# Rebalancing the Q/K normalisation of the attention phase: squares moved from ScalarE to GpSimd, K scaling moved from GpSimd to VectorE

A Trainium2 kernel in raw Bass, reviewed for correctness before it was run.

## The reference

~~~python
import math
import jax
import jax.numpy as jnp
from jax import lax
import numpy as np
D_MODEL = 1024
BATCH = 1
SEQ = 512
DEPTH = 2
N_HEADS = 8
Q_LORA = 256
KV_LORA = 128
QK_NOPE = 64
QK_ROPE = 32
QK_DIM = QK_NOPE + QK_ROPE
V_DIM = 64
ATTN_WIDTH = N_HEADS * V_DIM
ROPE_THETA = 10000.0
Q_BLOCK = 128
D_SSM = 512
GROUP_CH = 16
N_GROUPS = D_SSM // GROUP_CH
STATE = 64
DT_MIN = 0.001
DT_MAX = 0.1
D_FF = ((8 * D_MODEL + 3 * 256 - 1) // (3 * 256)) * 256
IN_COLS = Q_LORA + KV_LORA + QK_ROPE + D_SSM + 2 * D_MODEL
EPS = 1e-6
kernel_name = "mla_s5_gated_hybrid_encoder"
def _rmsnorm(x, g):
    xf = x.astype(jnp.float32)
    y = xf * lax.rsqrt(jnp.mean(xf * xf, axis=-1, keepdims=True) + EPS)
    return (y * g.astype(jnp.float32)).astype(x.dtype)
def _rope(x, cos, sin):
    half = x.shape[-1] // 2
    x1, x2 = x[..., :half], x[..., half:]
    c = cos[None, :, None, :].astype(x.dtype)
    s = sin[None, :, None, :].astype(x.dtype)
    return jnp.concatenate([x1 * c - x2 * s, x2 * c + x1 * s], axis=-1)
def _mla(cq, ckv, k_rope, cos, sin, q_lat_g, w_uq, kv_lat_g, w_uk, w_uv, q_norm_g, k_norm_g):
    bsz, seq, _ = cq.shape
    cq = _rmsnorm(cq, q_lat_g)
    ckv = _rmsnorm(ckv, kv_lat_g)
    q = (cq @ w_uq).reshape(bsz, seq, N_HEADS, QK_DIM)
    k_nope = (ckv @ w_uk).reshape(bsz, seq, N_HEADS, QK_NOPE)
    v = (ckv @ w_uv).reshape(bsz, seq, N_HEADS, V_DIM)
    k_r = jnp.broadcast_to(k_rope[:, :, None, :], (bsz, seq, N_HEADS, QK_ROPE))
    k = jnp.concatenate([k_nope, k_r], axis=-1)
    q = _rmsnorm(q, q_norm_g)
    k = _rmsnorm(k, k_norm_g)
    q = jnp.concatenate([q[..., :QK_NOPE], _rope(q[..., QK_NOPE:], cos, sin)], axis=-1)
    k = jnp.concatenate([k[..., :QK_NOPE], _rope(k[..., QK_NOPE:], cos, sin)], axis=-1)
    scale = 1.0 / math.sqrt(QK_DIM)
    n_blk = seq // Q_BLOCK
    qb = q.reshape(bsz, n_blk, Q_BLOCK, N_HEADS, QK_DIM).transpose(1, 0, 2, 3, 4)
    def attend(qi):
        s = jnp.einsum('bqhd,bkhd->bhqk', qi, k, preferred_element_type=jnp.float32) * scale
        p = jax.nn.softmax(s, axis=-1)
        return jnp.einsum('bhqk,bkhv->bqhv', p.astype(v.dtype), v)
    o = lax.map(attend, qb)
    return o.transpose(1, 0, 2, 3, 4).reshape(bsz, seq, ATTN_WIDTH)
def _scan_combine(left, right):
    a1, b1 = left
    a2, b2 = right
    return a1 * a2, a2 * b1 + b2
def _s5_bidir(u, lam_re, lam_im, log_dt, b_re, b_im, c_re, c_im, d_skip):
    bsz, seq, _ = u.shape
    uf = u.astype(jnp.float32)
    ug = uf.reshape(bsz, seq, N_GROUPS, GROUP_CH).astype(jnp.complex64)
    y = d_skip.astype(jnp.float32) * uf
    for direction in range(2):
        lam = lax.complex(lam_re[direction].astype(jnp.float32), lam_im[direction].astype(jnp.float32))
        dt = jnp.exp(log_dt[direction].astype(jnp.float32))[:, None]
        lam_bar = jnp.exp(lam * dt)
        bmat = lax.complex(b_re[direction].astype(jnp.float32), b_im[direction].astype(jnp.float32))
        b_bar = ((lam_bar - 1.0) / lam)[..., None] * bmat
        bu = jnp.einsum('bsgc,gpc->bsgp', ug, b_bar)
        a = jnp.broadcast_to(lam_bar[None, None], (1, seq, N_GROUPS, STATE))
        _, states = lax.associative_scan(_scan_combine, (a, bu), reverse=(direction == 1), axis=1)
        cmat = lax.complex(c_re[direction].astype(jnp.float32), c_im[direction].astype(jnp.float32))
        y = y + jnp.real(jnp.einsum('bsgp,gcp->bsgc', states, cmat)).reshape(bsz, seq, D_SSM)
    return y.astype(u.dtype)
def _swiglu(x, w_gate, w_up, w_down):
    return (jax.nn.silu(x @ w_gate) * (x @ w_up)) @ w_down
def setup_inputs(seed: int = 0) -> dict:
    key = jax.random.key(seed)
    ks = jax.random.split(key, 32)
    def nrm(k, shape, fan_in):
        return jax.random.normal(k, shape, jnp.float32) * (fan_in ** -0.5)
    def gain(k, shape):
        return 1.0 + 0.02 * jax.random.normal(k, shape, jnp.float32)
    L = DEPTH
    n_idx = jnp.arange(STATE, dtype=jnp.float32)
    lam_re = -0.5 + 0.01 * jax.random.normal(ks[15], (L, 2, N_GROUPS, STATE), jnp.float32)
    lam_im = math.pi * n_idx + 0.01 * jax.random.normal(ks[16], (L, 2, N_GROUPS, STATE), jnp.float32)
    log_dt = jax.random.uniform(ks[17], (L, 2, N_GROUPS), jnp.float32,
                                minval=math.log(DT_MIN), maxval=math.log(DT_MAX))
    return {
        "x": jax.random.normal(ks[0], (BATCH, SEQ, D_MODEL), jnp.float32),
        "norm1_g": gain(ks[1], (L, D_MODEL)),
        "w_in": nrm(ks[2], (L, D_MODEL, IN_COLS), D_MODEL),
        "q_lat_g": gain(ks[3], (L, Q_LORA)),
        "w_uq": nrm(ks[4], (L, Q_LORA, N_HEADS * QK_DIM), Q_LORA),
        "kv_lat_g": gain(ks[5], (L, KV_LORA)),
        "w_uk": nrm(ks[6], (L, KV_LORA, N_HEADS * QK_NOPE), KV_LORA),
        "w_uv": nrm(ks[7], (L, KV_LORA, N_HEADS * V_DIM), KV_LORA),
        "q_norm_g": gain(ks[8], (L, QK_DIM)),
        "k_norm_g": gain(ks[9], (L, QK_DIM)),
        "w_attn_up": nrm(ks[10], (L, ATTN_WIDTH, D_MODEL), ATTN_WIDTH),
        "ssm_lam_re": lam_re,
        "ssm_lam_im": lam_im,
        "ssm_log_dt": log_dt,
        "ssm_b_re": nrm(ks[11], (L, 2, N_GROUPS, STATE, GROUP_CH), 2 * GROUP_CH),
        "ssm_b_im": nrm(ks[12], (L, 2, N_GROUPS, STATE, GROUP_CH), 2 * GROUP_CH),
        "ssm_c_re": nrm(ks[13], (L, 2, N_GROUPS, GROUP_CH, STATE), 2 * STATE),
        "ssm_c_im": nrm(ks[14], (L, 2, N_GROUPS, GROUP_CH, STATE), 2 * STATE),
        "ssm_d": jax.random.normal(ks[18], (L, D_SSM), jnp.float32),
        "w_glu": nrm(ks[19], (L, D_SSM, 2 * D_MODEL), D_SSM),
        "w_o": nrm(ks[20], (L, D_MODEL, D_MODEL), D_MODEL),
        "norm2_g": gain(ks[21], (L, D_MODEL)),
        "w_ffn_gate": nrm(ks[22], (L, D_MODEL, D_FF), D_MODEL),
        "w_ffn_up": nrm(ks[23], (L, D_MODEL, D_FF), D_MODEL),
        "w_ffn_down": nrm(ks[24], (L, D_FF, D_MODEL), D_FF),
    }
def reference(x, norm1_g, w_in, q_lat_g, w_uq, kv_lat_g, w_uk, w_uv, q_norm_g, k_norm_g,
              w_attn_up, ssm_lam_re, ssm_lam_im, ssm_log_dt, ssm_b_re, ssm_b_im, ssm_c_re,
              ssm_c_im, ssm_d, w_glu, w_o, norm2_g, w_ffn_gate, w_ffn_up, w_ffn_down):
    seq = x.shape[1]
    inv_freq = 1.0 / (ROPE_THETA ** (jnp.arange(0, QK_ROPE, 2, dtype=jnp.float32) / QK_ROPE))
    ang = jnp.arange(seq, dtype=jnp.float32)[:, None] * inv_freq[None, :]
    cos, sin = jnp.cos(ang), jnp.sin(ang)
    o1 = Q_LORA
    o2 = o1 + KV_LORA
    o3 = o2 + QK_ROPE
    o4 = o3 + D_SSM
    o5 = o4 + D_MODEL
    for l in range(DEPTH):
        xn = _rmsnorm(x, norm1_g[l])
        proj = xn @ w_in[l]
        cq, ckv, k_rope = proj[..., :o1], proj[..., o1:o2], proj[..., o2:o3]
        u = proj[..., o3:o4]
        gate_a = jax.nn.sigmoid(proj[..., o4:o5])
        gate_b = jax.nn.sigmoid(proj[..., o5:])
        attn = _mla(cq, ckv, k_rope, cos, sin, q_lat_g[l], w_uq[l], kv_lat_g[l], w_uk[l],
                    w_uv[l], q_norm_g[l], k_norm_g[l])
        branch_a = attn @ w_attn_up[l]
        y = _s5_bidir(u, ssm_lam_re[l], ssm_lam_im[l], ssm_log_dt[l], ssm_b_re[l], ssm_b_im[l],
                      ssm_c_re[l], ssm_c_im[l], ssm_d[l])
        z = jax.nn.gelu(y) @ w_glu[l]
        branch_b = z[..., :D_MODEL] * jax.nn.sigmoid(z[..., D_MODEL:])
        x = x + (gate_a * branch_a + gate_b * branch_b) @ w_o[l]
        x = x + _swiglu(_rmsnorm(x, norm2_g[l]), w_ffn_gate[l], w_ffn_up[l], w_ffn_down[l])
    return x
_drawn_inputs = setup_inputs
def setup_inputs(seed=0):
    import zlib
    import numpy as np
    out = dict(_drawn_inputs(seed))
    spreads = {}
    factors = {'norm1_g': 7.756,
     'q_lat_g': 8.0,
     'kv_lat_g': 8.0,
     'q_norm_g': 8.0,
     'k_norm_g': 8.0,
     'ssm_lam_re': 8.0,
     'ssm_b_re': 3.269,
     'ssm_b_im': 3.287,
     'ssm_c_re': 3.261,
     'ssm_c_im': 3.247,
     'norm2_g': 2.679}
    for name, (base, spread) in spreads.items():
        noise = np.random.default_rng([zlib.crc32(name.encode()), seed]).standard_normal(out[name].shape)
        drawn = base * np.exp(spread * noise) if base else spread * noise
        out[name] = jnp.asarray(drawn.astype(out[name].dtype))
    for name, factor in factors.items():
        out[name] = (out[name] * factor).astype(out[name].dtype)
    return out
~~~

## The kernel before

This version passed the check below.

Parts that the change does not touch are left out, as marked.

~~~python
from contextlib import ExitStack
import numpy as np
import concourse.bass as bass
from concourse import mybir
ALU = mybir.AluOpType
ACT = mybir.ActivationFunctionType
AX = mybir.AxisListType
F32 = mybir.dt.float32
F32R = mybir.dt.float32r
P = 128
D_MODEL, SEQ, DEPTH = 1024, 512, 2
HEADS, QK, NOPE, ROPE, VD = 8, 96, 64, 32, 64
Q_LORA, KV_LORA = 256, 128
D_SSM, GCH, STATE = 512, 16, 64
D_FF = ((8 * D_MODEL + 3 * 256 - 1) // (3 * 256)) * 256
EPS = 1e-6
THETA = 10000.0
KT = D_MODEL // P
TT = SEQ // P
QC, LC = Q_LORA // P, (Q_LORA + KV_LORA) // P
LAT = Q_LORA + KV_LORA + ROPE
HALF = ROPE // 2
PAIRS = HEADS // 2
UNITS = 2 * TT
FB = D_FF // P
CHUNK = P // GCH
NCH = SEQ // CHUNK
BLOCKS = D_SSM // P
BG = P // GCH
PG = BG // 2
C8 = PG * 2
NPW = CHUNK + 1
KW = (2 * CHUNK - 1) * GCH
HC = D_MODEL // 2
S_U, S_LAT, S_GATE, S_ATT, S_UP, S_GLU, S_WO, S_FFN, S_DOWN = 0, 4, 8, 24, 28, 32, 40, 48, 92
SLABS = 116
RING = 4
STAGES = 2
AHEAD = 3
DOWN_SLABS = 12
C32 = BLOCKS * C8
PAR = 3 * C32 + 2 * C32 * GCH
DEEP = 3
QKV = 2 * (QK + NOPE + VD)
QKC = 2 * (QK + NOPE)
GCOLS = 2 * KT + LC
SM_SCALE = 1.0 / float(np.sqrt(QK))
MAGIC = 12582912.0
TWO_PI = 2 * np.pi
PI_A, PI_B = 6.28125, 0.00193500518798828125
PI_C = TWO_PI - PI_A - PI_B
PI_IN = 3.1415925
def build(nc, xT, stream, gcols, gqk, grows, dskip, params, cmat, rope, ident_in, out):
    with ExitStack() as ctx:
        def sem(name):
            return ctx.enter_context(nc.semaphore(name))
        def sb(name, shape, dt=F32):
            return ctx.enter_context(nc.sbuf_tensor(name, shape, dt))
        X = sb("X", [P, KT, SEQ])
# ... lines 60 to 65 left out
        gcol = sb("gcol", [P, GCOLS])
        gcol2 = sb("gcol2", [QK, 2])
        grow = sb("grow", [P, 2, ROPE])
        ctab = sb("ctab", [P, 4, TT, HALF])
        dsk = sb("dsk", [GCH, DEPTH * BLOCKS * BG])
        csb = sb("csb", [P, 2, TT, HALF])
        SS = sb("SS", [P, SEQ])
        RS = sb("RS", [P, SEQ])
        rscol = sb("rscol", [P, TT])
        lst = sb("lst", [P, 2, TT])
        kss = sb("kss", [P, TT])
        ast = sb("ast", [P, 2, TT * 2])
        mxs = sb("mxs", [P, DEEP])
        nmx = sb("nmx", [P, DEEP])
        psm = sb("psm", [P, DEEP])
        prc = sb("prc", [P, DEEP])
        KD = sb("KD", [GCH, BG * GCH])
        KR = sb("KR", [P, TT, ROPE])
# ... lines 84 to 87 left out
        ARENA = 109 * 1024
        ctx.enter_context(nc.sbuf_tensor("arena", [P, ARENA // 4 + 8], F32))
# ... lines 90 to 99 left out
        XGB = KT * SEQ * 4 * 2
# ... lines 101 to 114 left out
        LZ = r.take("LZ", [P, TT, LAT])
        U = r.take("U", [P, BG, NCH])
# ... lines 117 to 120 left out
        BB = r.take("BB", [P, 2, C32, GCH])
        BBb = r.take("BBb", [P, 2, C8, GCH])
        tmpp = r.take("tmpp", [P, 2, C8 // 2, P])
        BPI = r.take("BPI", [P, 2, C8, P])
# ... lines 125 to 128 left out
        CP = r.take("CP", [P, 2, C8, NPW * GCH])
        TR = r.take("TR", [P, 2, C8, NCH])
        decay = r.take("decay", [P, C8, NCH])
        S = r.take("S", [P, 2, C8, NCH])
        Toep = r.take("Toep", [P, BG, P])
        Kf = Region(work_at).take("Kf", [GCH, BG, KW])
        r2 = Region(in_at)
        RV = r2.take("RV", [P, 2, C8 * NCH])
        RT = r2.take("RT", [P, 2, C8 * NCH])
        Yb = Region(in_at).take("Yb", [NCH, CHUNK, P])
        Yt = SS
        r2 = Region(in_at)
        par = r2.take("par", [P, PAR])
        small = r2.take("small", [P, 26, C32])
        pwr = r2.take("pwr", [P, 2, C32, NPW])
        uT = Region(r.at - BG * P * 4).take("uT", [P, CHUNK, NCH])
        r = Region(XGB)
        qks = r.take("qks", [P, TT, 5 * VD])
        rt = r.take("rt", [P, 4, TT, 2, HALF])
        latTh = r.take("latTh", [P, LC, SEQ], F32R)
        latTl = r.take("latTl", [P, LC, SEQ], F32R)
        QW = r.take("QW", [P, TT, 2, QK])
        KW_ = r.take("KW_", [P, TT, 2, QK])
        vh = r.take("vh", [P, TT, P], F32R)
        vl = r.take("vl", [P, TT, P], F32R)
        qkTh = r.take("qkTh", [QK, 4, SEQ], F32R)
        qkTl = r.take("qkTl", [QK, 4, SEQ], F32R)
        prob = r.take("prob", [P, DEEP, SEQ])
        pTh = r.take("pTh", [P, 2, TT, 2 * P], F32R)
# ... lines 158 to 160 left out
        oTl = r.take("oTl", [P, PAIRS, SEQ], F32R)
        qkv = r.take("qkv", [P, TT, QKV])
        r = Region(XGB)
        yT = r.take("yT", [P, BLOCKS, CHUNK, NCH])
# ... lines 165 to 175 left out
        u_scr = nc.dram_tensor("u_scr", [BLOCKS, CHUNK, P, NCH], F32).ap()
        y_scr = nc.dram_tensor("y_scr", [BLOCKS, P, SEQ], F32).ap()
        ps = ctx.enter_context(nc.psum_tensor("ps", [P, 8, SEQ], F32))
# ... lines 179 to 211 left out
        cp_ready = sem("cp_ready")
        inT_ps = sem("inT_ps")
        inT_ready = sem("inT_ready")
        k_ps = sem("k_ps")
        k_copied = sem("k_copied")
        k_ready = sem("k_ready")
        toep_loaded = sem("toep_loaded")
        v_ps = sem("v_ps")
        s_ready = sem("s_ready")
        y_done = sem("y_done")
        y_copied = sem("y_copied")
        yt_ps = sem("yt_ps")
        yt_copied = sem("yt_copied")
        y_sent = sem("y_sent")
        y_loaded = sem("y_loaded")
        qkv_ps = sem("qkv_ps")
        qkv_copied = sem("qkv_copied")
        vh_ready = sem("vh_ready")
        v_ready = sem("v_ready")
        qk_sq = sem("qk_sq")
        qk_ss = sem("qk_ss")
        qk_rms = sem("qk_rms")
        qk_inv = sem("qk_inv")
        qk_ready = sem("qk_ready")
        qkT_ps = sem("qkT_ps")
        qkTh_ready = sem("qkTh_ready")
        qkT_ready = sem("qkT_ready")
        score_ps = sem("score_ps")
        max_ready = sem("max_ready")
        exp_ready = sem("exp_ready")
        prob_ready = sem("prob_ready")
        pT_ps = sem("pT_ps")
        pTh_ready = sem("pTh_ready")
        pT_ready = sem("pT_ready")
        pv_done = sem("pv_done")
        oh_ready = sem("oh_ready")
        o_ready = sem("o_ready")
        up_free = sem("up_free")
        gelu_ready = sem("gelu_ready")
        gy_ready = sem("gy_ready")
        sig_ready = sem("sig_ready")
        mix_ready = sem("mix_ready")
        xm_ready = sem("xm_ready")
        x2h_ready = sem("x2h_ready")
        x2_ready = sem("x2_ready")
        gn_ready = sem("gn_ready")
        silu_ready = sem("silu_ready")
# ... lines 259 to 265 left out
        TURN = ((0, 0), (2, 1), (1, 6), (3, 7))
# ... lines 267 to 282 left out
        def _(pool):
# ... lines 284 to 291 left out
            with pool.Fori(0, DEPTH) as l:
                for n in range(S_GATE):
                    remainder(SLABS * l + n, n % RING)
                def s5(b, more):
                    for j in range(4):
                        remainder(SLABS * l + S_GATE + 4 * b + j, j)
                        if more and j in (1, 2):
                            half = j - 1
                            if half == 0:
                                pool.wait_ge(inT_ps, BLOCKS * l + b + 2)
                                pool.sem_inc(pool_entered, 1)
                            c0 = C8 // 2 * half
                            sh = [P, C8 // 2, CHUNK, GCH]
                            cols = bass.ds(C8 * (b + 1) + c0, C8 // 2)
                            o = [BPI[:, r, c0:c0 + C8 // 2, :].rearrange("p c (s g) -> p c s g", g=GCH)
                                 for r in range(2)]
                            w = [pwi[:, r, cols, :][:, :, :, None].broadcast_to(sh) for r in range(2)]
                            a = [BB[:, r, cols, :][:, :, None, :].broadcast_to(sh) for r in range(2)]
                            t = [tmpp[:, r].rearrange("p c (s g) -> p c s g", g=GCH) for r in range(2)]
                            pool.tensor_tensor(o[0], a[0], w[0], ALU.mult)
                            pool.tensor_tensor(o[1], a[0], w[1], ALU.mult)
                            pool.tensor_tensor(t[0], a[1], w[1], ALU.mult)
                            pool.tensor_tensor(t[1], a[1], w[0], ALU.mult)
                            pool.drain()
                            pool.tensor_tensor(o[0], o[0], t[0], ALU.subtract)
                            pool.tensor_tensor(o[1], o[1], t[1], ALU.add).then_inc(bpi_ready, 1)
                            pool.drain()
                with pool.Fori(0, BLOCKS - 1) as b:
                    s5(b, True)
                s5(BLOCKS - 1, False)
                for j in range(PAIRS):
                    remainder(SLABS * l + S_ATT + j, j)
                def normed(n):
                    pool.wait_ge(qk_inv, n + 1)
                    pool.sem_inc(pool_entered, 1)
                    r2 = [ast[:, c, :].rearrange("p (t h) -> p t h", h=2) for c in range(2)]
                    pool.tensor_tensor(QW[:], qkv[:, :, 0:2 * QK].rearrange("p t (h q) -> p t h q", h=2),
                       r2[0][:, :, :, None].broadcast_to([P, TT, 2, QK]), ALU.mult)
                    pool.tensor_tensor(KW_[:, :, :, 0:NOPE], qkv[:, :, 2 * QK:QKC].rearrange("p t (h q) -> p t h q", h=2),
                       r2[1][:, :, :, None].broadcast_to([P, TT, 2, NOPE]), ALU.mult)
                    pool.tensor_tensor(KW_[:, :, :, NOPE:QK], KR[:, :, None, :].broadcast_to([P, TT, 2, ROPE]),
                       r2[1][:, :, :, None].broadcast_to([P, TT, 2, ROPE]), ALU.mult)
                    pool.drain()
                def rotated():
                    q1, q2 = QW[:, :, :, NOPE:NOPE + HALF], QW[:, :, :, NOPE + HALF:QK]
                    cs = [ctab[:, c, :, None, :].broadcast_to([P, TT, 2, HALF]) for c in range(4)]
                    for o, a, w in ((0, q1, cs[0]), (1, q2, cs[1]), (2, q2, cs[2]), (3, q1, cs[3])):
                        pool.tensor_tensor(rt[:, o], a, w, ALU.mult)
                    pool.drain()
                    pool.tensor_tensor(q1, rt[:, 0], rt[:, 1], ALU.subtract)
                    pool.tensor_tensor(q2, rt[:, 2], rt[:, 3], ALU.add)
                    pool.drain().then_inc(qk_ready, 1)
                def v_rest(n):
                    pool.wait_ge(vh_ready, n + 1)
                    pool.tensor_tensor(vl[:], qkv[:, :, QKC:QKV], vh[:].bitcast(F32), ALU.subtract).then_inc(v_ready, 1)
                normed(PAIRS * l)
                rotated()
                v_rest(PAIRS * l)
                with pool.Fori(0, PAIRS - 1) as hp:
                    normed(PAIRS * l + hp + 1)
                    rotated()
                    v_rest(PAIRS * l + hp + 1)
                with pool.Fori(0, (SLABS - S_UP) // RING) as i:
                    for s in range(RING):
                        remainder(SLABS * l + S_UP + RING * i + s, s)
        @block.scalar
        def _(act):
            def copy(o, i, **kw):
                return act.activation(o, i, ACT.Copy, **kw)
            def split(l, n, j):
                act.wait_ge(staged[j % STAGES], 16 * (SLABS // STAGES * l + 1) + 8 * (n - j % STAGES))
                act.wait_ge(slab_done, SLABS * l + n + 1)
                copy(wh[:, j, :], stage[:, j % STAGES, :]).then_inc(wh_ready, 1)
            for src, dst in ((ident_in, ident[:]), (dskip, dsk[:]), (rope, csb[:].rearrange("p a t h -> p (a t h)"))):
                act.dma_start(dst, src).then_inc(const_loaded, 16)
            act.sem_inc(yt_copied, 1)
            act.sem_inc(y_sent, 16)
            act.sem_inc(toep_loaded, 128)
            with act.Fori(0, DEPTH) as l:
                act.wait_ge(slab_done, RING + SLABS * l)
                act.dma_start(gcol[:], gcols[l]).then_inc(gain_loaded, 16)
                act.dma_start(gcol2[:], gqk[l]).then_inc(gain_loaded, 16)
                act.dma_start(grow[:].rearrange("p a q -> p (a q)"), grows[l]).then_inc(gain_loaded, 16)
# ... lines 375 to 379 left out
                for k in range(KT):
# ... lines 381 to 383 left out
                    copy(xgh[:, k, :], X[:, k, :], scale=gcol[:, k:k + 1])
                    act.activation(sq[:, k % 2, :], X[:, k, :], ACT.Square).then_inc(xh_ready, 1)
                act.wait_ge(par_loaded, 32 * l + 32)
                act.activation(small[:, 0, :], par[:, 2 * C32:3 * C32], ACT.Exp).then_inc(dt_ready, 1)
# ... lines 388 to 411 left out
                def squares_of_latents():
                    act.drain()
                    for t in range(TT):
                        act.activation(lsq[:, t, 0:Q_LORA], LZ[:, t, 0:Q_LORA], ACT.Square, accum_out=lst[:, 0, t:t + 1])
                        act.activation(lsq[:, t, Q_LORA:LC * P], LZ[:, t, Q_LORA:LC * P], ACT.Square,
                                       accum_out=lst[:, 1, t:t + 1])
                        act.activation(lsq[:, t, LC * P:LAT], LZ[:, t, LC * P:LAT], ACT.Square,
                                       accum_out=kss[:, t:t + 1])
                    act.drain()
# ... lines 421 to 449 left out
                                last = copy(Yb[:].rearrange("k s (g c) -> k g s c", c=GCH)[:, gi::2, :, :],
                                            ps[0:NCH, 2 + gi, :].rearrange("k (g s c) -> k g s c", s=CHUNK, c=GCH))
                            last.then_inc(y_copied, 1)
                        if j == 3 and first:
                            squares_of_latents()
                        act.wait_ge(gate_free, 2 * KT * l + 4 * b + (j + 3))
                        act.activation(gates[:, 4 * b + j, :], gates[:, 4 * b + j, :], ACT.Sigmoid).then_inc(gate_done, 1)
                    act.wait_ge(yt_ps, BLOCKS * l + b + 1)
                    act.wait_ge(y_sent, 16 * (BLOCKS * l + b + 1))
                    copy(Yt[:], ps[:, 2, :]).then_inc(yt_copied, 1)
                    act.wait_ge(yt_copied, BLOCKS * l + b + 2)
                    act.dma_start(y_scr[b], Yt[:]).then_inc(y_sent, 16)
                s5(0, True)
                with act.Fori(1, BLOCKS) as b:
                    s5(b)
                split(l, S_ATT + AHEAD, AHEAD)
                act.wait_ge(latT_ps, l + 1)
                for c in range(LC):
                    last = copy(latTh[:, c, :], ps[:, 5 + c, :], scale=gcol[:, 2 * KT + c:2 * KT + c + 1])
                last.then_inc(latTh_ready, 1)
                def raw(n, t):
                    act.wait_ge(qkv_ps, TT * n + t + 1)
                    copy(qkv[:, t, :], ps[:, 6 + t % 2, 0:QKV]).then_inc(qkv_copied, 1)
                def squares(n):
                    act.wait_ge(qkv_copied, TT * n + TT)
                    act.activation(qks[:], qkv[:, :, 0:QKC], ACT.Square).then_inc(qk_sq, 1)
                def root(n):
                    act.wait_ge(qk_ss, n + 1)
                    act.activation(ast[:], ast[:], ACT.Sqrt, bias=eps[:], scale=1.0 / QK).then_inc(qk_rms, 1)
                def turned(n):
                    for i, (c, bank) in enumerate(TURN):
                        act.wait_ge(qkT_ps, 4 * n + i + 1)
                        copy(qkTh[:, c, :], ps[0:QK, bank, :], scale=gcol2[:, c // 2:c // 2 + 1]).then_inc(qkTh_ready, 1)
                def units(hp, last):
                    n = PAIRS * l + hp
                    for u in range(UNITS + 2):
                        at = UNITS * n + u
                        if u >= 2:
                            v = u - 2
                            act.wait_ge(pT_ps, at - 1)
                            if v >= 4 and v % 2 == 0:
                                act.wait_ge(pv_done, 4 * n + (v // 2 - 1))
                            copy(pTh[:, v // 2 % 2, :, v % 2 * P:(v % 2 + 1) * P],
                                 ps[:, 2 + v % 2, :].rearrange("p (t q) -> p t q", q=P)).then_inc(pTh_ready, 1)
                        if u < UNITS:
                            e, bank = u % DEEP, u % 2
                            act.wait_ge(max_ready, at + 1)
                            if u >= DEEP:
                                act.wait_ge(pT_ps, at - 2)
                            act.activation(prob[:, e, :], ps[:, bank, :], ACT.Exp, bias=nmx[:, e:e + 1],
                                           scale=SM_SCALE, accum_out=psm[:, e:e + 1]).then_inc(exp_ready, 1)
                        if not last and 1 <= u <= TT:
                            if u == 1:
                                act.wait_ge(v_ready, n + 1)
                            raw(n + 1, u - 1)
                        if not last:
                            if u == TT:
                                squares(n + 1)
                            if u == 1 + TT:
                                root(n + 1)
                        elif u in (1, 3, 5):
                            split(l, S_UP + u // 2, u // 2)
                    if not last:
                        turned(n + 1)
                    act.wait_ge(pv_done, 4 * n + 4)
                    copy(oTh[0:VD, hp, :], ps[0:VD, 4, :])
                    copy(oTh[VD:P, hp, :], ps[VD:P, 5, :]).then_inc(oh_ready, 1)
                    if not last:
                        copy(vh[:], qkv[:, :, QKC:QKV]).then_inc(vh_ready, 1)
                for t in range(TT):
                    raw(PAIRS * l, t)
                squares(PAIRS * l)
                copy(vh[:], qkv[:, :, QKC:QKV]).then_inc(vh_ready, 1)
                root(PAIRS * l)
                turned(PAIRS * l)
                with act.Fori(0, PAIRS - 1) as hp:
                    units(hp, False)
                units(PAIRS - 1, True)
                act.wait_ge(o_ready, PAIRS * l + PAIRS + 1)
                act.wait_ge(y_sent, 16 * (BLOCKS * l + BLOCKS + 1))
                act.dma_start(yT[:].rearrange("p b s k -> p b (s k)"),
                              y_scr.rearrange("b p n -> p b n")).then_inc(y_loaded, 16)
                for j in range(4):
                    split(l, S_UP + AHEAD + j, (AHEAD + j) % RING)
                    if j == 0:
                        act.wait_ge(y_loaded, 16 * l + 16)
                    if j >= 2:
                        act.wait_ge(gy_ready, BLOCKS * l + j - 1)
                    act.activation(gel[:, j % 2, :].rearrange("p (k s) -> p s k", s=CHUNK), yT[:, j, :, :],
                                   ACT.Gelu_apprx_tanh).then_inc(gelu_ready, 1)
                with act.Fori(0, KT // 4) as i:
                    for j in range(4):
                        m = 4 * i + j
                        split(l, S_GLU + AHEAD + m, (AHEAD + j) % RING)
                        act.wait_ge(slab_done, RING + SLABS * l + S_GLU + 1 + m)
                        act.wait_ge(mix_ready, KT * l + m + 1)
                        act.activation(sig[:, j % 2, :], ps[:, 5 + 2 * (j % 2), :], ACT.Sigmoid).then_inc(sig_ready, 1)
                with act.Fori(0, KT // 4) as i:
                    for j in range(4):
# ... lines 549 to 552 left out
                        copy(xg2h[:, m, :], X[:, m, :], scale=gcol[:, bass.ds(m + KT, 1)])
                        act.activation(sq[:, j % 2, :], X[:, m, :], ACT.Square).then_inc(x2h_ready, 1)
                act.wait_ge(stat_ready, 2 * l + 2)
                act.activation(RS[:], ps[:, 0, :], ACT.Sqrt, bias=eps[:], scale=1.0 / D_MODEL).then_inc(rms_ready, 1)
# ... lines 557 to 570 left out
        def _(dve):
            tt, ts, stt, cp = dve.tensor_tensor, dve.tensor_scalar, dve.scalar_tensor_tensor, dve.tensor_copy
            MUL, ADD, SUB = ALU.mult, ALU.add, ALU.subtract
# ... lines 574 to 585 left out
            with dve.Fori(0, DEPTH) as l:
# ... lines 587 to 600 left out
                dve.drain()
                ts(f(14), f(13), float(CHUNK), None, MUL)
                dve.drain()
                ts(f(15, 2), f(13, 2), 1.0 / TWO_PI, MAGIC, MUL, ADD)
                dve.drain()
                ts(f(15, 2), f(15, 2), MAGIC, None, SUB)
                dve.drain()
                for c in (PI_A, PI_B, PI_C):
# ... lines 609 to 611 left out
                dve.drain()
                ts(f(5, 2), f(3, 2), -1.0, None, MUL)
                dve.drain()
                tt(f(5, 2), f(5, 2), f(3, 2), ALU.min)
                dve.drain()
                ts(f(5, 2), f(5, 2), TWO_PI / 4, None, ADD).then_inc(ang_ready, 1)
                dve.wait_ge(rms_ready, 2 * l + 1)
                dve.reciprocal(RS[:], RS[:]).then_inc(rs_ready, 1)
                dve.drain()
                def turns(b, tmp):
                    cols = bass.ds(C8 * b, C8)
                    cp(TR[:, 0, :, 0], rot[:, 2, cols])
                    cp(TR[:, 1, :, 0], rot[:, 1, cols])
                    cp(decay[:], rot[:, 0, cols][:, :, None].broadcast_to([P, C8, NCH]))
                    dve.drain()
                    dve.memset(decay[:, :, 0], 0.0)
                    m = 1
                    while m < NCH:
                        w = [TR[:, r, :, m - 1:m].broadcast_to([P, C8, m]) for r in range(2)]
                        a = [TR[:, r, :, 0:m] for r in range(2)]
                        o = [TR[:, r, :, m:2 * m] for r in range(2)]
# ... lines 633 to 636 left out
                def matrices(b):
# ... lines 638 to 640 left out
                    o = [CP[:, r].rearrange("p c (s g) -> p c s g", g=GCH) for r in range(2)]
                    w = [pwc[:, r, cols, :][:, :, :, None].broadcast_to(sh) for r in range(2)]
                    a = [Call[:, bass.ds(b, 1), r, :].rearrange("p o (c g) -> p (o c) g", g=GCH)[:, :, None, :]
                         .broadcast_to(sh) for r in range(2)]
                    t = [work[:, r, :].rearrange("p (c s g) -> p c s g", s=NPW, g=GCH) for r in range(2)]
                    tt(t[0], a[1], w[1], MUL)
# ... lines 647 to 655 left out
                for j in range(4):
# ... lines 657 to 664 left out
                    if j == 0:
# ... lines 666 to 670 left out
                        dve.drain()
                        ts(f(19), f(17), 1.0, None, SUB)
                        tt(f(20), f(20), f(21), ADD)
                        dve.drain()
# ... lines 675 to 682 left out
                    if j == 1:
# ... lines 684 to 689 left out
                        for m in (1, 2, 4):
                            w = [pwr[:, r, :, m:m + 1].broadcast_to([P, C32, m]) for r in range(2)]
                            a = [pwr[:, r, :, 1:m + 1] for r in range(2)]
                            o = [pwr[:, r, :, m + 1:2 * m + 1] for r in range(2)]
# ... lines 694 to 696 left out
                    if j == 2:
                        w = [f(22 + 2 * r)[:, :, None].broadcast_to([P, C32, GCH]) for r in range(2)]
                        t = [work[:, r, 0:C32 * GCH].rearrange("p (c g) -> p c g", g=GCH) for r in range(2)]
                        complex_product([BB[:, 0], BB[:, 1]], [Bv[:, 0], Bv[:, 1]], w, t)
# ... lines 701 to 709 left out
                complex_product([BPI[:, r].rearrange("p c (s g) -> p c s g", g=GCH) for r in range(2)],
                                [BB[:, r, 0:C8, None, :].broadcast_to(sh) for r in range(2)],
                                [pwi[:, r, 0:C8, :, None].broadcast_to(sh) for r in range(2)],
                                [work[:, r, 0:C8 * P].rearrange("p (c s g) -> p c s g", s=CHUNK, g=GCH)
                                 for r in range(2)]).then_inc(bpi_ready, 2)
# ... lines 715 to 720 left out
                def latents():
                    dve.wait_ge(lat_rms, l + 1)
                    dve.reciprocal(lst[:], lst[:])
                    kr = LZ[:, :, LC * P:LAT]
                    tt(kr, kr, grow[:, 1:2, :].broadcast_to([P, TT, ROPE]), MUL)
                    dve.drain()
                    for t in range(TT):
                        ts(LZ[:, t, 0:Q_LORA], LZ[:, t, 0:Q_LORA], lst[:, 0, t:t + 1], None, MUL)
                        ts(LZ[:, t, Q_LORA:LC * P], LZ[:, t, Q_LORA:LC * P], lst[:, 1, t:t + 1], None, MUL)
                    k1_, k2_ = LZ[:, :, LC * P:LC * P + HALF], LZ[:, :, LC * P + HALF:LAT]
                    cos, sin = csb[:, 0, :, :], csb[:, 1, :, :]
                    for o, a, b in ((0, k1_, cos), (1, k2_, sin), (2, k2_, cos), (3, k1_, sin)):
                        tt(krt[:, o, :, :], a, b, MUL)
                    dve.drain()
                    tt(KR[:, :, 0:HALF], krt[:, 0, :, :], krt[:, 1, :, :], SUB)
                    tt(KR[:, :, HALF:ROPE], krt[:, 2, :, :], krt[:, 3, :, :], ADD)
                    for o, trig, g in ((0, cos, 0), (1, sin, 1), (2, cos, 1), (3, sin, 0)):
                        tt(ctab[:, o, :, :], trig, grow[:, 0:1, g * HALF:(g + 1) * HALF].broadcast_to([P, TT, HALF]), MUL)
                    dve.drain().then_inc(latn_ready, 1)
                def s5(b, more, first=False):
# ... lines 741 to 771 left out
                    kd = KD[:].rearrange("p (g c) -> p g c", c=GCH)
                    tt(kd, ident[0:GCH, None, 0:GCH].broadcast_to([GCH, BG, GCH]),
                       dsk[:, bass.ds(BG * (BLOCKS * l + b), BG)][:, :, None].broadcast_to([GCH, BG, GCH]), MUL)
                    for gi in range(2):
                        kv = ps[0:GCH, 4 + 2 * gi:6 + 2 * gi, :].rearrange("p b (h c) -> p (b h) c", h=2)
# ... lines 777 to 787 left out
                    gate(b, 3)
                    dve.drain()
                s5(0, True, first=True)
                with dve.Fori(1, BLOCKS - 1) as b:
                    s5(b, True)
                s5(BLOCKS - 1, False)
                dve.wait_ge(latTh_ready, l + 1)
                for c in range(LC):
                    last = stt(latTl[:, c, :], ps[:, 5 + c, :], gcol[:, 2 * KT + c:2 * KT + c + 1],
                               latTh[:, c, :].bitcast(F32), MUL, SUB)
                last.then_inc(latT_ready, 1)
                def sums(n):
                    dve.wait_ge(qk_sq, n + 1)
                    dve.tensor_reduce(ast[:, 0, :], qks[:, :, 0:2 * QK].rearrange("p t (h q) -> p t h q", h=2),
                                      AX.X, ADD)
                    dve.tensor_reduce(ast[:, 1, :], qks[:, :, 2 * QK:QKC].rearrange("p t (h q) -> p t h q", h=2),
                                      AX.X, ADD)
                    dve.drain()
                    k2 = ast[:, 1, :].rearrange("p (t h) -> p t h", h=2)
                    tt(k2, k2, kss[:, :, None].broadcast_to([P, TT, 2]), ADD).then_inc(qk_ss, 1)
                def inverse(n):
                    dve.wait_ge(qk_rms, n + 1)
                    dve.reciprocal(ast[:], ast[:]).then_inc(qk_inv, 1)
                def turned(n):
                    for i, (c, bank) in enumerate(TURN):
                        dve.wait_ge(qkTh_ready, 4 * n + (i + 1))
                        stt(qkTl[:, c, :], ps[0:QK, bank, :], gcol2[:, c // 2:c // 2 + 1],
                            qkTh[:, c, :].bitcast(F32), MUL, SUB).then_inc(qkT_ready, 1)
                def output(hp):
                    dve.wait_ge(oh_ready, PAIRS * l + hp + 1)
                    tt(oTl[0:VD, hp, :], ps[0:VD, 4, :], oTh[0:VD, hp, :].bitcast(F32), SUB)
                    tt(oTl[VD:P, hp, :], ps[VD:P, 5, :], oTh[VD:P, hp, :].bitcast(F32), SUB).then_inc(o_ready, 1)
                def units(hp, first=False, last=False):
                    n = PAIRS * l + hp
                    for u in range(UNITS + 2):
                        at = UNITS * n + u
                        if 1 <= u <= UNITS:
                            e = (u - 1) % DEEP
                            dve.wait_ge(exp_ready, at)
                            dve.reciprocal(prc[:, e:e + 1], psm[:, e:e + 1])
                            dve.drain()
                            ts(prob[:, e, :], prob[:, e, :], prc[:, e:e + 1], None, MUL).then_inc(prob_ready, 1)
                        if u < UNITS:
                            e = u % DEEP
                            dve.wait_ge(score_ps, at + 1)
                            dve.reduce_max(mxs[:, e:e + 1], ps[:, u % 2, :], AX.X)
                            dve.drain()
                            ts(nmx[:, e:e + 1], mxs[:, e:e + 1], -SM_SCALE, None, MUL).then_inc(max_ready, 1)
                        if u == 1 and not first:
                            output(hp - 1)
                        if u >= 2:
                            v = u - 2
                            o = (slice(None), v // 2 % 2, slice(None), slice(v % 2 * P, (v % 2 + 1) * P))
                            dve.wait_ge(pTh_ready, at - 1)
                            tt(pTl[o], ps[:, 2 + v % 2, :].rearrange("p (t q) -> p t q", q=P),
# ... lines 843 to 853 left out
                units(0, first=True)
                with dve.Fori(1, PAIRS - 1) as hp:
                    units(hp)
                units(PAIRS - 1, last=True)
                output(PAIRS - 1)
# ... lines 859 to 917 left out
        def _(pe):
# ... lines 919 to 931 left out
            with pe.Fori(0, DEPTH) as l:
# ... lines 933 to 1030 left out
                    for t in range(TT):
                        last = pe.transpose(ps[:, 5 + c, t * P:(t + 1) * P], LZ[:, t, c * P:(c + 1) * P], ident[:])
                last.then_inc(latT_ps, 1)
                pe.wait_ge(gate_free, 2 * KT * l + 2 * KT + 2)
                pe.wait_ge(yt_copied, BLOCKS * l + BLOCKS + 1)
                pe.wait_ge(latT_ready, l + 1)
                enter()
                def qkv_tile(hp, t):
                    n = PAIRS * l + hp
                    if t == 0:
                        pe.wait_ge(wl_ready, SLABS * l + S_ATT + hp + 1)
                    if t >= 2:
                        pe.wait_ge(qkv_copied, TT * n + t - 1)
                    wp = [w[:, hp, :] for w in (wh, wl)]
                    tok = slice(t * P, (t + 1) * P)
                    o = ps[:, 6 + t % 2, :]
                    for c in range(QC):
                        products(o[:, 0:2 * QK], (latTh[:, c, tok], latTl[:, c, tok]),
                                 [w[:, c * 2 * QK:(c + 1) * 2 * QK] for w in wp], c == 0, c == QC - 1)
                    last = products(o[:, 2 * QK:QKV], (latTh[:, QC, tok], latTl[:, QC, tok]),
                                    [w[:, 4 * QK:4 * QK + 2 * P] for w in wp], True, True)
                    last.then_inc(qkv_ps, 1)
                def turn(n):
                    pe.wait_ge(qk_ready, n + 1)
                    pe.sem_inc(slab_done, 1)
                    for c, bank in TURN:
                        for t in range(TT):
                            last = pe.transpose(ps[0:QK, bank, t * P:(t + 1) * P], (QW, KW_)[c // 2][:, t, c % 2, :],
                                                ident[:])
                        last.then_inc(qkT_ps, 1)
                def units(hp, last_pair):
                    n = PAIRS * l + hp
                    for u in range(UNITS + 3):
                        at = UNITS * n + u
                        if u < UNITS:
                            h, tok = u // TT, slice((u % TT) * P, (u % TT + 1) * P)
                            if u % TT == 0:
                                pe.wait_ge(qkT_ready, 4 * n + 2 * (h + 1))
                            if u >= 2:
                                pe.wait_ge(exp_ready, at - 1)
                            products(ps[:, u % 2, :], (qkTh[:, h, tok], qkTl[:, h, tok]),
                                     (qkTh[:, 2 + h, :], qkTl[:, 2 + h, :]), True, True).then_inc(score_ps, 1)
                        if not last_pair and 1 <= u <= TT:
                            if u == 1:
                                pe.wait_ge(qkT_ready, 4 * n + 4)
                            qkv_tile(hp + 1, u - 1)
                        if 2 <= u < UNITS + 2:
                            v = u - 2
# ... lines 1079 to 1101 left out
                turn(PAIRS * l)
                with pe.Fori(0, PAIRS - 1) as hp:
                    units(hp, False)
                units(PAIRS - 1, True)
                pe.wait_ge(o_ready, PAIRS * l + PAIRS + 1)
# ... lines 1107 to 1160 left out
def lay_out(x, norm1_g, w_in, q_lat_g, w_uq, kv_lat_g, w_uk, w_uv, q_norm_g, k_norm_g,
            w_attn_up, ssm_lam_re, ssm_lam_im, ssm_log_dt, ssm_b_re, ssm_b_im, ssm_c_re,
            ssm_c_im, ssm_d, w_glu, w_o, norm2_g, w_ffn_gate, w_ffn_up, w_ffn_down):
    L = DEPTH
# ... lines 1165 to 1174 left out
    put(S_GATE, 2 * KT, cols(w_in[:, :, LAT + D_SSM:], P))
    put(S_ATT, PAIRS, cols(w_uq, 2 * QK))
    put(S_ATT, PAIRS, cols(w_uk, P), 4 * QK)
    put(S_ATT, PAIRS, cols(w_uv, P), 4 * QK + P)
    put(S_UP, 4, cols(w_attn_up, 2 * P))
    glu = np.concatenate([cols(w_glu[:, :, :D_MODEL], P), cols(w_glu[:, :, D_MODEL:], P)], -1)
# ... lines 1181 to 1192 left out
    rows = np.stack([q_norm_g, k_norm_g], 1)
    grows = np.broadcast_to(rows[:, :, NOPE:].reshape(L, 1, 2 * ROPE), (L, P, 2 * ROPE))
    gqk = np.concatenate([rows[:, :, :NOPE], np.ones((L, 2, ROPE), np.float32)], -1).transpose(0, 2, 1)
    dskip = ssm_d.reshape(L, BLOCKS, BG, GCH).transpose(3, 0, 1, 2).reshape(GCH, -1)
    def state(a):
        a = a.reshape((L, 2, BLOCKS, PG, 2, STATE, -1))
        return a.transpose(0, 4, 5, 2, 3, 1, 6).reshape(L, P, BLOCKS, -1)
    dt = np.broadcast_to(ssm_log_dt[..., None], ssm_log_dt.shape + (STATE,))
    params = np.concatenate([state(a).reshape(L, P, -1) for a in (
        ssm_lam_re, ssm_lam_im, dt, ssm_b_re, ssm_b_im)], -1)
    cmat = np.concatenate([state(c.transpose(0, 1, 2, 4, 3)) for c in (ssm_c_re, ssm_c_im)], -1).reshape(L, P, -1)
    inv_freq = (1.0 / (np.float32(THETA) ** (np.arange(0, ROPE, 2, dtype=np.float32) / ROPE))).astype(np.float32)
    ang = np.arange(SEQ, dtype=np.float32)[:, None] * inv_freq[None, :]
    rope = np.stack([np.cos(ang), np.sin(ang)]).astype(np.float32)
    rope = rope.reshape(2, TT, P, HALF).transpose(2, 0, 1, 3).reshape(P, -1)
# ... lines 1208 to 1211 left out
def kernel(**inputs):
# ... lines 1213 to 1217 left out
    for name, a in data.items():
        a = np.ascontiguousarray(a)
        arrays[f"in_{name}"] = a
        args.append(nc.dram_tensor(f"in_{name}", a.shape, mybir.dt.from_np(a.dtype), kind="ExternalInput").ap())
    args.append(nc.dram_tensor("out_x", (KT, P, SEQ), F32, kind="ExternalOutput").ap())
# ... lines 1223 to 1226 left out
~~~

## The change

The change spreads the per-pair RMS normalisation of q and k more evenly over the engines. GpSimd now squares each token tile of `qkv` as soon as that tile is copied out of PSUM, which relieves ScalarE of one large `Square`. VectorE writes the normalised K tile `KW_` right after it has inverted the roots, while GpSimd scales and rotates only Q. The single `qk_ready` semaphore becomes `q_ready` and `k_normed`, and TensorE waits for both before it transposes.

~~~diff
--- before.py
+++ after.py
@@ -231,9 +231,10 @@
         qk_sq = sem("qk_sq")
         qk_ss = sem("qk_ss")
         qk_rms = sem("qk_rms")
         qk_inv = sem("qk_inv")
-        qk_ready = sem("qk_ready")
+        k_normed = sem("k_normed")
+        q_ready = sem("q_ready")
         qkT_ps = sem("qkT_ps")
         qkTh_ready = sem("qkTh_ready")
         qkT_ready = sem("qkT_ready")
         score_ps = sem("score_ps")
@@ -320,18 +321,19 @@
                     s5(b, True)
                 s5(BLOCKS - 1, False)
                 for j in range(PAIRS):
                     remainder(SLABS * l + S_ATT + j, j)
+                def squares(n):
+                    for t in range(TT):
+                        pool.wait_ge(qkv_copied, TT * n + t + 1)
+                        last = pool.tensor_tensor(qks[:, t, :], qkv[:, t, 0:QKC], qkv[:, t, 0:QKC], ALU.mult)
+                    last.then_inc(qk_sq, 1)
                 def normed(n):
                     pool.wait_ge(qk_inv, n + 1)
                     pool.sem_inc(pool_entered, 1)
-                    r2 = [ast[:, c, :].rearrange("p (t h) -> p t h", h=2) for c in range(2)]
                     pool.tensor_tensor(QW[:], qkv[:, :, 0:2 * QK].rearrange("p t (h q) -> p t h q", h=2),
-                       r2[0][:, :, :, None].broadcast_to([P, TT, 2, QK]), ALU.mult)
-                    pool.tensor_tensor(KW_[:, :, :, 0:NOPE], qkv[:, :, 2 * QK:QKC].rearrange("p t (h q) -> p t h q", h=2),
-                       r2[1][:, :, :, None].broadcast_to([P, TT, 2, NOPE]), ALU.mult)
-                    pool.tensor_tensor(KW_[:, :, :, NOPE:QK], KR[:, :, None, :].broadcast_to([P, TT, 2, ROPE]),
-                       r2[1][:, :, :, None].broadcast_to([P, TT, 2, ROPE]), ALU.mult)
+                                       ast[:, 0, :].rearrange("p (t h) -> p t h", h=2)[:, :, :, None]
+                                       .broadcast_to([P, TT, 2, QK]), ALU.mult)
                     pool.drain()
                 def rotated():
                     q1, q2 = QW[:, :, :, NOPE:NOPE + HALF], QW[:, :, :, NOPE + HALF:QK]
                     cs = [ctab[:, c, :, None, :].broadcast_to([P, TT, 2, HALF]) for c in range(4)]
@@ -339,16 +341,18 @@
                         pool.tensor_tensor(rt[:, o], a, w, ALU.mult)
                     pool.drain()
                     pool.tensor_tensor(q1, rt[:, 0], rt[:, 1], ALU.subtract)
                     pool.tensor_tensor(q2, rt[:, 2], rt[:, 3], ALU.add)
-                    pool.drain().then_inc(qk_ready, 1)
+                    pool.drain().then_inc(q_ready, 1)
                 def v_rest(n):
                     pool.wait_ge(vh_ready, n + 1)
                     pool.tensor_tensor(vl[:], qkv[:, :, QKC:QKV], vh[:].bitcast(F32), ALU.subtract).then_inc(v_ready, 1)
+                squares(PAIRS * l)
                 normed(PAIRS * l)
                 rotated()
                 v_rest(PAIRS * l)
                 with pool.Fori(0, PAIRS - 1) as hp:
+                    squares(PAIRS * l + hp + 1)
                     normed(PAIRS * l + hp + 1)
                     rotated()
                     v_rest(PAIRS * l + hp + 1)
                 with pool.Fori(0, (SLABS - S_UP) // RING) as i:
@@ -469,11 +473,8 @@
                 last.then_inc(latTh_ready, 1)
                 def raw(n, t):
                     act.wait_ge(qkv_ps, TT * n + t + 1)
                     copy(qkv[:, t, :], ps[:, 6 + t % 2, 0:QKV]).then_inc(qkv_copied, 1)
-                def squares(n):
-                    act.wait_ge(qkv_copied, TT * n + TT)
-                    act.activation(qks[:], qkv[:, :, 0:QKC], ACT.Square).then_inc(qk_sq, 1)
                 def root(n):
                     act.wait_ge(qk_ss, n + 1)
                     act.activation(ast[:], ast[:], ACT.Sqrt, bias=eps[:], scale=1.0 / QK).then_inc(qk_rms, 1)
                 def turned(n):
@@ -502,10 +503,8 @@
                             if u == 1:
                                 act.wait_ge(v_ready, n + 1)
                             raw(n + 1, u - 1)
                         if not last:
-                            if u == TT:
-                                squares(n + 1)
                             if u == 1 + TT:
                                 root(n + 1)
                         elif u in (1, 3, 5):
                             split(l, S_UP + u // 2, u // 2)
@@ -517,9 +516,8 @@
                     if not last:
                         copy(vh[:], qkv[:, :, QKC:QKV]).then_inc(vh_ready, 1)
                 for t in range(TT):
                     raw(PAIRS * l, t)
-                squares(PAIRS * l)
                 copy(vh[:], qkv[:, :, QKC:QKV]).then_inc(vh_ready, 1)
                 root(PAIRS * l)
                 turned(PAIRS * l)
                 with act.Fori(0, PAIRS - 1) as hp:
@@ -807,8 +805,14 @@
                     tt(k2, k2, kss[:, :, None].broadcast_to([P, TT, 2]), ADD).then_inc(qk_ss, 1)
                 def inverse(n):
                     dve.wait_ge(qk_rms, n + 1)
                     dve.reciprocal(ast[:], ast[:]).then_inc(qk_inv, 1)
+                    dve.drain()
+                    inv = ast[:, 1, :].rearrange("p (t h) -> p t h", h=2)
+                    tt(KW_[:, :, :, 0:NOPE], qkv[:, :, 2 * QK:QKC].rearrange("p t (h q) -> p t h q", h=2),
+                       inv[:, :, :, None].broadcast_to([P, TT, 2, NOPE]), MUL)
+                    tt(KW_[:, :, :, NOPE:QK], KR[:, :, None, :].broadcast_to([P, TT, 2, ROPE]),
+                       inv[:, :, :, None].broadcast_to([P, TT, 2, ROPE]), MUL).then_inc(k_normed, 1)
                 def turned(n):
                     for i, (c, bank) in enumerate(TURN):
                         dve.wait_ge(qkTh_ready, 4 * n + (i + 1))
                         stt(qkTl[:, c, :], ps[0:QK, bank, :], gcol2[:, c // 2:c // 2 + 1],
@@ -1050,9 +1054,10 @@
                     last = products(o[:, 2 * QK:QKV], (latTh[:, QC, tok], latTl[:, QC, tok]),
                                     [w[:, 4 * QK:4 * QK + 2 * P] for w in wp], True, True)
                     last.then_inc(qkv_ps, 1)
                 def turn(n):
-                    pe.wait_ge(qk_ready, n + 1)
+                    pe.wait_ge(q_ready, n + 1)
+                    pe.wait_ge(k_normed, n + 1)
                     pe.sem_inc(slab_done, 1)
                     for c, bank in TURN:
                         for t in range(TT):
                             last = pe.transpose(ps[0:QK, bank, t * P:(t + 1) * P], (QW, KW_)[c // 2][:, t, c % 2, :],
~~~

## The check

The check is the build for the chip, then a run in the instruction-level simulator with its race detector on. The run must end, and the outputs must be finite and agree with the reference within bounds. The ways it can end:

A. it passes
B. a data race: two accesses to the same memory (SBUF, PSUM or DRAM) that nothing orders, a PSUM bank conflict among them
C. a semaphore race: a wait that different increments can meet, or an increment or clear that is not ordered with a wait and can change what the wait sees
D. deadlock or hang: instructions wait on each other for ever, whether the build finds the cycle, the simulator stops, or the run times out
E. NaN or inf turns up in an output or on the way
F. wrong values: finite, but they differ from the reference by more than the check allows
G. a read of memory that was never written or still holds another tile's data, or an access out of bounds
H. the build refuses the kernel: no space, an operand or instruction that the hardware rules do not allow, or a check of the builder such as low-precision accumulation
I. the chip stops the program with an error

## The review, before the run

**`qks`.** GpSimd `squares(n)` writes it and VectorE `sums(n)` reads it after `qk_sq`.
- The next write, `squares(n+1)`, follows `normed(n)` on GpSimd. That waited for `qk_inv` at n+1, which VectorE raises after the reductions. Safe.
- The four tile products carry one increment, on the last. This is the pattern already used for `bpi_ready`.
- For pair 0 the arena bytes are free. The first `qkv_copied` comes after TensorE's waits on `yt_copied` and `latT_ready`.

**`ast`.** VectorE drains between the reciprocal and the K products. `sums(n+1)` overwrites `ast` only after `qk_sq` of n+1, which GpSimd raises after draining `normed(n)`. Safe.

**`KW_`.** VectorE now writes it.
- TensorE's transposes of pair n-1 finished before `qkT_ps`, then `qkTh_ready`, which VectorE's `turned(n-1)` awaited. Safe.
- For pair n, TensorE waits with `pe.wait_ge(k_normed, n + 1)`. There is one increment per `inverse` call.

**`qkv` overwritten by `raw(n+1, t)`.**
- GpSimd's reads are covered by `act.wait_ge(v_ready, n + 1)`.
- VectorE's new read of the K columns is covered indirectly. `k_normed` gates the transposes, and ScalarE waited for `qkT_ps` up to 4n+4 in `turned(n)` before that `raw`. Safe.

**Deadlock.** GpSimd runs `v_rest(n)`, then `squares(n+1)`. ScalarE needs `v_ready` for its first `raw(n+1)`, GpSimd needs those copies, and ScalarE's `root(n+1)` then needs `qk_ss`. The chain has no cycle.

**Shapes and arithmetic.** QKC is 320, as is 5·VD. The K broadcasts are the old ones on another engine, and VectorE already runs four-dimensional products of this kind. Squaring by multiplication changes nothing that matters.

**`qkv` read by ScalarE itself.** The removed `squares(n)` on ScalarE did more than square. It opened with `act.wait_ge(qkv_copied, TT * n + TT)`, a wait of ScalarE on its own four copies. In the opening of each layer the old order was four `raw`, `squares`, then `copy(vh[:], qkv[:, :, QKC:QKV])`. That wait therefore also guarded the `vh` copy. Now the copy directly follows `raw(PAIRS * l, 3)`.

It reads columns 320 to 447 of all four tiles, each written by `copy(qkv[:, t, :], ...)` on the same engine. What still orders each tile, with n = PAIRS·l:
- Tiles 0 and 1 are ordered. `raw(n, 3)` waits for `qkv_ps` at 4n+4, and TensorE's tile 3 had waited for `qkv_copied` at 4n+2.
- Tiles 2 and 3 are not. Nothing makes ScalarE wait for `qkv_copied` 4n+3 or 4n+4 before the `vh` copy. `root` waits on `qk_ss`, but it comes after the copy.

Program order does not close this. The Trainium skill's "ScalarE: Activation LUTs" says back-to-back ACTIVATEs overlap by about 93 ns. Its "VectorE: DVE Perf Modes" reports stale same-engine read-after-write without a semaphore, including a ScalarE accumulator output used as the next operation's scale. The kernel treats ScalarE the same way: `squares_of_latents` starts with `act.drain()`, and the deleted line was itself a self-wait.

Inside `units` the `vh` copy is safe. `root(n + 1)` and `turned(n + 1)` precede it, and `qk_ss` depends on `qk_sq`, which depends on all four `qkv_copied` increments. Only the opening of each layer is exposed, already at layer 0.

**Least trusted place:** the opening `copy(vh[:], qkv[:, :, QKC:QKV])`. It needs `act.wait_ge(qkv_copied, TT * PAIRS * l + TT)` in front, or to be placed after `root(PAIRS * l)`. The race detector should report the read of `qkv` against the write by `raw`.

Chances: A 9%, B 84%, C 2%, D 2%, E 0.5%, F 1%, G 0.5%, H 0.5%, I 0.5%.

Forecast: B

## The result

The version failed with a data race.

~~~text
RaceCondition: Single-core race (core 0)
READ(qkv_98) without proper synchronization with prior op WRITE(qkv_98) which is Activation instruction #188, but this READ is only synchronized with Activation instructions through #187.
Prior Instruction I-948 : ACT Activation wait:S[qkv_ps]>=R[Activation_tmp_945] out=[dt.float32@qkv_98_set+896:[[1792, 128], [1, 448]]] in=[dt.float32@ps_set+3072:[[4096, 128], [1, 448]], 0, 1, 0] func=ActivationFunctionType.Copy  update:S[qkv_copied]++1
Current Instruction I-953 : ACT Activation out=[dt.float32r@vh_89_set:[[512, 128], [1, 512]]] in=[dt.float32@qkv_98_set+320:[[1792, 128], [448, 4], [1, 128]], 0, 1, 0] func=ActivationFunctionType.Copy  update:S[vh_ready]++1
~~~

## The repair

A later version passed the same check. Against the failing version:

~~~diff
--- before.py
+++ after.py
@@ -511,20 +511,20 @@
                     if not last:
                         turned(n + 1)
                     act.wait_ge(pv_done, 4 * n + 4)
                     copy(oTh[0:VD, hp, :], ps[0:VD, 4, :])
                     copy(oTh[VD:P, hp, :], ps[VD:P, 5, :]).then_inc(oh_ready, 1)
                     if not last:
                         copy(vh[:], qkv[:, :, QKC:QKV]).then_inc(vh_ready, 1)
                 for t in range(TT):
                     raw(PAIRS * l, t)
+                root(PAIRS * l)
                 copy(vh[:], qkv[:, :, QKC:QKV]).then_inc(vh_ready, 1)
-                root(PAIRS * l)
                 turned(PAIRS * l)
                 with act.Fori(0, PAIRS - 1) as hp:
                     units(hp, False)
                 units(PAIRS - 1, True)
                 act.wait_ge(o_ready, PAIRS * l + PAIRS + 1)
                 act.wait_ge(y_sent, 16 * (BLOCKS * l + BLOCKS + 1))
                 act.dma_start(yT[:].rearrange("p b s k -> p b (s k)"),
                               y_scr.rearrange("b p n -> p b n")).then_inc(y_loaded, 16)
                 for j in range(4):
~~~

## Why

**The fault.** In the opening of each layer, ScalarE runs four `raw(PAIRS * l, t)` copies. Each writes one token tile of `qkv`, 448 columns wide. In the version that passed, `squares(PAIRS * l)` followed, and its first line was `act.wait_ge(qkv_copied, TT * n + TT)`. Through that line ScalarE waited for its own four copies to complete.

The change moved the squaring to GpSimd and the waits on `qkv_copied` went with it. The next ScalarE instruction is now `copy(vh[:], qkv[:, :, QKC:QKV])`, which reads columns 320 to 447 of all four tiles. The tool treats two activations of one engine that touch the same bytes as unordered unless that engine itself waits, directly or through another engine, for the first to complete, or drains in between.

**How the message comes about.** The write is at `qkv_98_set+896`. Since 896 = 2 × 448, this is the copy of tile t = 2. The read is the `vh` copy, at offset 320 with the pattern `[448, 4], [1, 128]`, so it covers tile 2.

The read is "only synchronized with Activation instructions through #187", while the write is #188. The only self-ordering left is indirect:
- ScalarE's copy of tile 3 waits for `qkv_ps` at 4n+4.
- TensorE issued tile 3 after `pe.wait_ge(qkv_copied, TT * n + t - 1)`, which is 4n+2 for t = 3.
- That covers tiles 0 and 1 and no more.

The four copies stand in a row, so #187 fits the copy of tile 1, although the message does not print that instruction. Tile 3 is just as unordered. The message names one pair, the one with tile 2.

The `vh` copy inside `units` does not have the gap. There `root(n + 1)` and `turned(n + 1)` come before it.

**The repair.** It moves `root(PAIRS * l)` in front of the `vh` copy and does nothing else. `root` opens with `act.wait_ge(qk_ss, n + 1)`, and the chain behind that wait is closed:
- All four `qkv_copied` increments come first.
- GpSimd's `squares(n)` waits for each of them in turn and raises `qk_sq` on its last product.
- VectorE's `sums(n)` waits for `qk_sq` and raises `qk_ss`.

When ScalarE passes that wait, all four tiles have been written. This is a real ordering, so it cures the race and does not merely quiet the check.

The move adds no cycle. The path to `qk_ss` needs neither `vh_ready` nor `vh`, because GpSimd reaches `v_rest` only after `squares`, `normed` and `rotated`. The price is that the opening `vh` copy starts after the reductions. The repair leaves the copy inside `units` alone, and the version passed, which supports that place being safe.

A direct `act.wait_ge(qkv_copied, TT * PAIRS * l + TT)` before the copy would restore the old self-wait (not run).

**Not settled.** No run shows whether any value came out wrong.

## On a chip

It could do harm, because the Trainium skill's "ScalarE: Activation LUTs" says back-to-back ACTIVATEs overlap by about 93 ns and "VectorE: DVE Perf Modes" reports stale same-engine reads without a semaphore, a ScalarE accumulator output among them. The `vh` copy reads tile 0 first and comes to tiles 2 and 3 only after 256 and 384 elements, so the writes may often land in time, but nothing in the code guarantees it. No run on a chip is shown.

## The review in hindsight

The review was right in letter, place and cause. The deciding step was its remark that "The removed `squares(n)` on ScalarE did more than square": it asked what else the deleted wait had been guarding, not only who now does the squaring.

It then counted what order remained, with tiles 0 and 1 covered through TensorE's wait at 4n+2 and tiles 2 and 3 uncovered. The message agrees, naming the write at offset 896, which is tile 2. It also separated the opening from the copy inside `units`, and the passing repair left that copy untouched.

It offered two remedies. The second, placing the copy after `root(PAIRS * l)`, is the one that ran and passed.

## What to carry to other kernels

When work moves from one engine to another, list every wait that leaves with it, and ask which later instructions of the old engine relied on that wait. A wait of an engine on its own semaphore is no ornament: two ScalarE instructions in program order, one writing and one reading the same SBUF bytes, counted as a race here. For several producing instructions, count up to which one the remaining indirect waits reach, because covering the first two of four tiles is not enough. Check the prologue of a pipelined loop apart from its body, since the same line can be ordered in one and not in the other.
